# A change to a kernel

A Trainium2 kernel in raw Bass for eight cores. Each change is traced through the code before it is run; then its result is given, and at the end why.

## The inputs

From the reference program:

~~~python
D_MODEL = 1024
BATCH = 4
SEQ = 8192
DEPTH = 1
MIX_WIDTH = D_MODEL
ATTN_WIDTH = MIX_WIDTH // 2
SSM_WIDTH = MIX_WIDTH - ATTN_WIDTH
HEAD_DIM = 64
N_HEADS = ATTN_WIDTH // HEAD_DIM
DILATED_BRANCHES = ((128, 1), (512, 4), (2048, 16))
BLOCK = 128
SSM_GROUP = 16
N_SSM_GROUPS = SSM_WIDTH // SSM_GROUP
STATE_DIM = 64
D_FF = 2816
IN_WIDTH = 3 * ATTN_WIDTH + SSM_WIDTH
NORM_EPS = 1e-6
DT_MIN = 1e-3
DT_MAX = 1e-1
def setup_inputs(seed: int = 0) -> dict:
    key = jax.random.key(seed)
    ks = jax.random.split(key, 24)
    f32 = jnp.float32
    L = DEPTH
    def nrm(k, shape, scale):
        return jax.random.normal(k, shape, f32) * scale
    def gain(k):
        return 1.0 + 0.05 * jax.random.normal(k, (L, D_MODEL), f32)
    n_idx = jnp.arange(STATE_DIM, dtype=f32)
    a_re = -0.5 + 0.01 * jax.random.normal(ks[9], (L, N_SSM_GROUPS, STATE_DIM), f32)
    a_im = math.pi * n_idx + 0.01 * jax.random.normal(ks[10], (L, N_SSM_GROUPS, STATE_DIM), f32)
    log_dt = jax.random.uniform(ks[11], (L, N_SSM_GROUPS), f32,
                                math.log(DT_MIN), math.log(DT_MAX))
    return {
        "x": jax.random.normal(ks[0], (BATCH, SEQ, D_MODEL), f32),
        "ffn1_pre_g": gain(ks[1]),
        "ffn1_w_in": nrm(ks[2], (L, D_MODEL, 2 * D_FF), D_MODEL ** -0.5),
        "ffn1_w_out": nrm(ks[3], (L, D_FF, D_MODEL), D_FF ** -0.5),
        "ffn1_post_g": gain(ks[4]),
        "mix_pre_g": gain(ks[5]),
        "w_mix_in": nrm(ks[6], (L, D_MODEL, IN_WIDTH), D_MODEL ** -0.5),
        "a_re": a_re,
        "a_im": a_im,
        "log_dt": log_dt,
        "b_re": nrm(ks[12], (L, N_SSM_GROUPS, STATE_DIM, SSM_GROUP), (2 * SSM_GROUP) ** -0.5),
        "b_im": nrm(ks[13], (L, N_SSM_GROUPS, STATE_DIM, SSM_GROUP), (2 * SSM_GROUP) ** -0.5),
        "c_re": nrm(ks[14], (L, N_SSM_GROUPS, SSM_GROUP, STATE_DIM), (2 * STATE_DIM) ** -0.5),
        "c_im": nrm(ks[15], (L, N_SSM_GROUPS, SSM_GROUP, STATE_DIM), (2 * STATE_DIM) ** -0.5),
        "d_skip": nrm(ks[16], (L, SSM_WIDTH), 1.0),
        "w_glu": nrm(ks[17], (L, SSM_WIDTH, SSM_WIDTH), SSM_WIDTH ** -0.5),
        "b_glu": nrm(ks[18], (L, SSM_WIDTH), 0.01),
        "w_mix_out": nrm(ks[19], (L, MIX_WIDTH, D_MODEL), MIX_WIDTH ** -0.5),
        "mix_post_g": gain(ks[20]),
        "ffn2_pre_g": gain(ks[21]),
        "ffn2_w_in": nrm(ks[22], (L, D_MODEL, 2 * D_FF), D_MODEL ** -0.5),
        "ffn2_w_out": nrm(ks[23], (L, D_FF, D_MODEL), D_FF ** -0.5),
        "ffn2_post_g": gain(ks[7]),
    }
~~~

## The kernel

This version passes the check below. Parts that the changes do not touch are left out, as marked.

~~~python
import numpy as np
from contextlib import ExitStack
import concourse.bass as bass
import concourse.mybir as mybir
from concourse.bass_utils import run_bass_kernel_spmd
F32 = mybir.dt.float32
BF16 = mybir.dt.bfloat16
AF = mybir.ActivationFunctionType
ALU = mybir.AluOpType
D = 1024
DFF = 2816
NF = DFF // 128
SEQ = 8192
HALF = 4096
T = 512
NT_ALL = SEQ // T
NT_OWN = HALF // T
EPS = 1e-6
NCORES = 8
# ... lines 20 to 23 left out
def dview(t, c0, nchunks, t0, ntok):
    return t[c0 * 128:(c0 + nchunks) * 128, t0:t0 + ntok].rearrange("(c p) t -> p c t", p=128)
def build():
    nc = bass.Bass("TRN2", target_bir_lowering=False)
    def ext(name, shape, dt=F32):
        return nc.dram_tensor(name, shape, dt, kind="ExternalInput").ap()
    def internal(name, shape, dt):
        return nc.dram_tensor(name, shape, dt, kind="Internal").ap()
    xT = ext("xT", [D, SEQ])
    gains = ext("gains", [128, 48])
    w1_in = ext("ffn1_w_in", [D, 2 * DFF])
    w1_out = ext("ffn1_w_out", [DFF, D])
    w2_in = ext("ffn2_w_in", [D, 2 * DFF])
    w2_out = ext("ffn2_w_out", [DFF, D])
# ... lines 38 to 45 stand in the diff
    ssm_v_d = ext("ssm_v", [128, 16])
    swap_d = ext("swapm", [128, 128])
    w_glu = ext("w_glu", [512, 512])
    sel_d = ext("sel", [128, 64 * 128])
    selT_d = ext("selT", [128, 64 * 128])
    cmask_d = ext("cmask", [128, 128])
    dstk_d = ext("dstk", [128, 32])
    w_mix_out = ext("w_mix_out", [D, D])
# ... lines 54 to 59 stand in the diff
        def sem(name):
            return gs.enter_context(nc.semaphore(name))
        ones = nc.alloc_sbuf_tensor("ones", [128, 128], BF16)
        gsb = nc.alloc_sbuf_tensor("gsb", [128, 48], F32)
        ghalf = nc.alloc_sbuf_tensor("ghalf", [128, 48], F32)
        s_ones, s_gsb, s_ghalf = sem("s_ones"), sem("s_gsb"), sem("s_ghalf")
        def gcol(tile_, gi, c):
            return tile_[:, gi * 8 + c:gi * 8 + c + 1]
# ... lines 68 to 79 left out
        def ffn_phase(nm, src, tiles, w_in, w_out, g_pre, g_post, store_x, next_g, store_h):
            n = len(tiles)
            nstore = [sum(1 for t in tiles[:i] if t[1] is not None) for i in range(n + 1)]
            with ExitStack() as st:
                def S(name, shape, dt):
                    return st.enter_context(nc.sbuf_tensor(nm + name, shape, dt))
                def PS(name):
                    return st.enter_context(nc.psum_tensor(nm + name, [128, T], F32))
# ... lines 88 to 105 left out
                s_win = [[sem("%s_win%d%d" % (nm, h, b)) for b in range(NB)] for h in range(2)]
                s_wout = [sem("%s_wout%d" % (nm, b)) for b in range(2)]
                s_x, s_xacc, s_st = sem(nm + "_x"), sem(nm + "_xacc"), sem(nm + "_st")
                s_sth = [sem("%s_sth%d" % (nm, i)) for i in range(2)]
                pe_g, pe_u, pe_y = sem(nm + "_pe_g"), sem(nm + "_pe_u"), sem(nm + "_pe_y")
                pe_sa, pe_sb = sem(nm + "_pe_sa"), sem(nm + "_pe_sb")
                act_g, act_y = sem(nm + "_act_g"), sem(nm + "_act_y")
                act_ra, act_rb = sem(nm + "_act_ra"), sem(nm + "_act_rb")
                dve_m, dve_qa, dve_qb = sem(nm + "_dve_m"), sem(nm + "_dve_qa"), sem(nm + "_dve_qb")
                dve_rc, dve_n, dve_r, dve_h = sem(nm + "_dve_rc"), sem(nm + "_dve_n"), sem(nm + "_dve_r"), sem(nm + "_dve_h")
# ... lines 116 to 134 left out
                def engines(block):
                    @block.gpsimd
                    def _(e):
                        wv = w_in.rearrange("(k p) f -> p k f", p=128)
                        for b in range(NB):
                            for h in range(2):
                                c0 = h * DFF + b * fb
# ... lines 142 to 362 left out
        def ssm_persist(st):
            def S(name, shape, dt):
                return st.enter_context(nc.sbuf_tensor("s2" + name, shape, dt))
# ... lines 366 to 370 left out
        def inproj_phase(W):
# ... lines 372 to 374 left out
            with ExitStack() as st:
                def S(name, shape, dt):
                    return st.enter_context(nc.sbuf_tensor("ip" + name, shape, dt))
                def PS(name):
                    return st.enter_context(nc.psum_tensor("ip" + name, [128, T], F32))
                wmi = S("w", [128, 8, 2048], BF16)
                hin = [S("h%d" % i, [128, 8, T], BF16) for i in range(2)]
                stg = [S("stg%d" % i, [128, 16, T], BF16) for i in range(2)]
                pp = [PS("p%d" % i) for i in range(4)]
# ... lines 384 to 400 left out
                s_w = [sem("ip_w%d" % b) for b in range(4)]
                s_h = [sem("ip_h%d" % i) for i in range(2)]
                s_st = [sem("ip_st%d" % i) for i in range(2)]
                s_par, s_idb = sem("ip_par"), sem("ip_idb")
                pe_p = sem("ip_pe_p")
                act_p, dve_p = sem("ip_act_p"), sem("ip_dve_p")
                g_dve, g_act, g_pe, g_bd = sem("g_dve"), sem("g_act"), sem("g_pe"), sem("g_bd")
                are, aim, ldt = prm[:, 0:32], prm[:, 32:64], prm[:, 64:96]
                dt_, lr, li, mag, angs, angc, m_, t1, t2, t3, wr, wi = [t[:] for t in tmpv]
                K0 = 7
                params = [(sv, ssm_v_d), (W["swp"], swap_d), (idf, ident_d), (prm, ssm_a_d),
                          (bab, ssm_b_d.rearrange("p (a g c) -> p a g c", a=2, g=32)),
# ... lines 413 to 418 stand in the diff
                PER = 5
                CH = {}
                def pw(k):
                    return POWr[:, K0 + k, :], POWi[:, K0 + k, :]
                def gen_dve(e):
                    cnt = 0
                    def go(ins):
                        nonlocal cnt
                        cnt += 1
                        ins.then_inc(g_dve, 1)
                        e.wait_ge(g_dve, cnt)
                    def tt(o, a, b, op):
# ... lines 431 to 578 left out
                def gen_act(e):
                    e.wait_ge(s_par, 16 * len(params))
                    e.activation(out=dt_, in_=ldt, func=AF.Exp).then_inc(g_act, 1)
# ... lines 582 to 584 left out
                    e.activation(out=mag, in_=lr, func=AF.Exp).then_inc(g_act, 1)
# ... lines 586 to 589 left out
                    for g in range(32):
                        yield
                        e.wait_ge(g_pe, g + 1)
                        e.activation(out=Bdec[:, g, :], in_=psF[:, 0:128], func=AF.Copy).then_inc(g_bd, 1)
# ... lines 594 to 622 left out
                def engines(block):
                    @block.gpsimd
                    def _(e):
# ... lines 626 to 628 left out
                        for b in range(4):
                            e.dma_start(out=wmi[:, :, b * 512:(b + 1) * 512], in_=wv[:, :, b * 512:(b + 1) * 512]).then_inc(s_w[b], 16)
                        e.wait_ge(s_idb, 32)
                    @block.sync
                    def _(e):
                        for t, d in params:
                            e.dma_start(out=t[:], in_=d).then_inc(s_par, 16)
                        for ti in range(NT_ALL):
                            if ti >= 2:
                                e.wait_ge(pe_p, first[ti - 1])
                            e.dma_start(out=hin[ti % 2][:], in_=dview(h2T, 0, 8, ti * T, T)).then_inc(s_h[ti % 2], 16)
                    @block.vector
                    def _(e):
                        gen = gen_dve(e)
                        m = 0
                        for ti in range(NT_ALL):
                            sl = ti % 2
                            for cc in range(c_lo(ti), 16):
# ... lines 647 to 653 stand in the diff
                                    else:
                                        e.tensor_copy(out=stg[sl][:, cc, :], in_=pp[m % 4][:]).then_inc(dve_p, 1)
                                m += 1
                                advance(gen, PER)
                        advance(gen, 1 << 30)
                    @block.scalar
                    def _(e):
                        gen = gen_act(e)
                        m = 0
                        for ti in range(NT_ALL):
                            sl = ti % 2
                            for cc in range(c_lo(ti), 16):
# ... lines 666 to 672 stand in the diff
                                    else:
                                        e.activation(out=stg[sl][:, cc, :], in_=pp[m % 4][:], func=AF.Copy).then_inc(act_p, 1)
                                m += 1
# ... lines 676 to 686 stand in the diff
                        m = 0
                        for ti in range(NT_ALL):
                            sl = ti % 2
                            e.wait_ge(s_h[sl], 16 * (ti // 2 + 1))
                            for cc in range(c_lo(ti), 16):
                                if m >= 4:
# ... lines 693 to 700 stand in the diff
                        advance(gen, 1 << 30)
# ... lines 702 to 876 stand in the diff
            with ExitStack() as st:
                def S(name, shape, dt):
                    return st.enter_context(nc.sbuf_tensor("s2" + name, shape, dt))
                def PS(name):
                    return st.enter_context(nc.psum_tensor("s2" + name, [128, T], F32))
                sel = S("sel", [128, 64, 128], BF16)
# ... lines 883 to 887 left out
                uT = S("uT", [128, SEQ], BF16)
# ... lines 889 to 895 left out
                s_sel, s_u, s_so = sem("s2_sel"), sem("s2_u"), sem("s2_so")
                pe_a, pe_y = sem("s2_pe_a"), sem("s2_pe_y")
                act_v, dve_v = sem("s2_act_v"), sem("s2_dve_v")
                act_y, dve_y = sem("s2_act_y"), sem("s2_dve_y")
                dve_R, dve_t = sem("s2_dve_R"), sem("s2_dve_t")
                act_g, dve_g, pe_g = sem("s2_act_g"), sem("s2_dve_g"), sem("s2_pe_g")
# ... lines 902 to 934 left out
                def engines(block):
# ... lines 936 to 946 left out
                    def _(e):
# ... lines 948 to 954 left out
                        for q in range(4):
                            e.wait_ge(s_u, 16 * (q + 1))
                            for pr in range(4):
                                for m, kind, ab, hf, i in items(q, pr):
# ... lines 959 to 962 left out
                                    if kind == "U":
                                        for s_ in range(8):
                                            ins = e.matmul(pt[:], lhsT=sel[:, gm * 8 + s_, :], rhs=uv[:, hf * 8:(hf + 1) * 8, s_, :], start=(s_ == 0), stop=(s_ == 7))
# ... lines 966 to 1095 left out
        def outproj_phase():
            with ExitStack() as st:
                def S(name, shape, dt):
                    return st.enter_context(nc.sbuf_tensor("op" + name, shape, dt))
# ... lines 1100 to 1117 left out
                def engines(block):
# ... lines 1119 to 1124 left out
                    def _(e):
                        for ti in range(NT_OWN):
                            sl = ti % 2
# ... lines 1128 to 1134 left out
                    def _(e):
                        for b in range(2):
                            e.wait_ge(s_w[b], 16)
                        for ti in range(NT_OWN):
                            sl = ti % 2
                            e.wait_ge(s_c[sl], 16 * (ti // 2 + 1))
                            for j in range(8):
# ... lines 1142 to 1144 left out
                                for k in range(8):
                                    ins = e.matmul(pY[m % 2][:], lhsT=wmo[:, k, j * 128:(j + 1) * 128], rhs=cin[sl][:, k, :], start=(k == 0), stop=(k == 7))
                                ins.then_inc(pe_y, 1)
# ... lines 1148 to 1150 left out
                            for c in range(8):
                                ins = e.matmul(pS[:], lhsT=ones[:], rhs=sq[:, c, :], start=(c == 0), stop=(c == 7))
                            ins.then_inc(pe_s, 1)
                    @block.scalar
                    def _(e):
                        for ti in range(NT_OWN):
                            for j in range(8):
# ... lines 1158 to 1161 left out
                                e.activation(out=ysb[:, j, :], in_=pY[m % 2][:], func=AF.Copy).then_inc(act_y, 1)
                            e.wait_ge(act_y, 8 * (ti + 1))
                            e.activation(out=sq[:], in_=ysb[:], func=AF.Square).then_inc(act_q, 1)
                            e.wait_ge(pe_s, ti + 1)
                            e.activation(out=rstd[:], in_=pS[:], func=AF.Sqrt, bias=EPS, scale=1.0 / D).then_inc(act_r, 1)
                            e.wait_ge(dve_o, 8 * (ti + 1))
                            e.dma_start(out=dview(x2T, 0, 8, ti * T, T), in_=xin[ti % 2][:]).then_inc(s_st[ti % 2], 16)
                        for sl in range(2):
                            e.wait_ge(s_st[sl], 16 * (NT_OWN // 2))
                    @block.vector
                    def _(e):
                        for ti in range(NT_OWN):
                            sl = ti % 2
                            e.wait_ge(act_r, ti + 1)
                            e.reciprocal(out=rstd[:], in_=rstd[:]).then_inc(dve_r, 1)
                            e.wait_ge(dve_r, ti + 1)
                            e.wait_ge(s_x[sl], 16 * (ti // 2 + 1))
                            for c in range(8):
# ... lines 1180 to 1182 left out
                                e.tensor_tensor(out=xin[sl][:, c, :], in0=xin[sl][:, c, :], in1=ysb[:, c, :], op=ALU.add).then_inc(dve_o, 1)
        dve_g2 = sem("s2_dve_rtmp")
# ... lines 1185 to 1200 left out
def make_inputs(inputs):
    x = np.asarray(inputs["x"], dtype=np.float32)
    g = np.zeros((128, 48), np.float32)
    for i, k in enumerate(["ffn1_pre_g", "ffn1_post_g", "mix_pre_g", "mix_post_g", "ffn2_pre_g", "ffn2_post_g"]):
        g[:, i * 8:(i + 1) * 8] = np.asarray(inputs[k], np.float32)[0].reshape(8, 128).T
    common = {
        "gains": g,
        "ffn1_w_in": np.ascontiguousarray(inputs["ffn1_w_in"][0], dtype=np.float32),
        "ffn1_w_out": np.ascontiguousarray(inputs["ffn1_w_out"][0], dtype=np.float32),
# ... lines 1210 to 1227 stand in the diff
    a_re = np.asarray(inputs["a_re"], f32)[0]
    a_im = np.asarray(inputs["a_im"], f32)[0]
    ldt = np.asarray(inputs["log_dt"], f32)[0]
    ssm_a = np.zeros((128, 96), f32)
    ssm_a[:, 0:32] = np.tile(a_re.T, (2, 1))
    ssm_a[:, 32:64] = np.tile(a_im.T, (2, 1))
# ... lines 1234 to 1236 left out
    ssm_b = np.stack([np.concatenate([b_re, b_im], 0), np.concatenate([b_im, b_re], 0)], axis=1)
    c_re = np.asarray(inputs["c_re"], f32)[0].transpose(2, 0, 1)
    c_im = np.asarray(inputs["c_im"], f32)[0].transpose(2, 0, 1)
    ssm_c = np.stack([np.concatenate([c_re, c_im], 0), np.concatenate([c_im, c_re], 0)], axis=1)
# ... lines 1241 to 1252 left out
    common.update({"sel": selm.reshape(128, -1), "selT": selTm.reshape(128, -1), "cmask": cmask, "dstk": dstk})
    ssm_v = np.zeros((128, 16), f32)
    ssm_v[:, 0:4] = np.asarray(inputs["d_skip"], f32)[0].reshape(4, 128).T
    ssm_v[:, 4:8] = np.asarray(inputs["b_glu"], f32)[0].reshape(4, 128).T
    ssm_v[:64, 8] = 1.0
    ssm_v[64:, 8] = -1.0
    ssm_v[:, 9] = -ssm_v[:, 8]
    swapm = np.zeros((128, 128), f32)
    swapm[np.arange(128), (np.arange(128) + 64) % 128] = 1.0
    common.update({"ssm_a": ssm_a, "ssm_b": np.ascontiguousarray(ssm_b.reshape(128, -1)),
# ... lines 1263 to 1269 stand in the diff
        xt = np.zeros((D, SEQ), np.float32)
        if hf == 0:
            xt[:, HALF:] = x[b, :HALF].T
        else:
# ... lines 1274 to 1280 stand in the diff
    nc = build()
    in_maps = make_inputs(inputs)
    res = run_bass_kernel_spmd(nc, in_maps, core_ids=list(range(NCORES)))
    out = np.zeros((4, SEQ, D), np.float32)
    for c in range(NCORES):
        b, hf = c // 2, c % 2
        out[b, hf * HALF:(hf + 1) * HALF] = res.results[c]["outT"].T
    return out
~~~

## The check

Each version is built for the chip and then run in the instruction-level simulator with its race detector on. The run must end, and the outputs must be finite and agree with the reference within bounds. A version can fail by a data race, a semaphore race, a deadlock, NaN or inf, wrong values, a read of memory that it has not written, or a refusal by the build. The simulator fills memory that was never written with NaN and refuses most reads of bytes that still belong to an earlier tile.

## Change 1, to the kernel above

~~~diff
--- before.py
+++ after.py
@@ -38,8 +38,7 @@
     outT = nc.dram_tensor("outT", [D, HALF], F32, kind="ExternalOutput").ap()
     w_mix_in = ext("w_mix_in", [D, 2048])
     ident_d = ext("ident", [128, 128])
-    atab_d = ext("atab", [128, 24 * 256])
-    btab_d = ext("btab", [128, 24 * 128])
+    base_d = ext("base", [128, 512])
     ssm_a_d = ext("ssm_a", [128, 96])
     ssm_b_d = ext("ssm_b", [128, 2 * 32 * 16])
     ssm_c_d = ext("ssm_c", [128, 2 * 32 * 16])
@@ -54,6 +53,8 @@
     x1T = internal("x1T", [D, HALF], F32)
     qkvuT = internal("qkvuT", [2048, SEQ], BF16)
     catT = internal("catT", [D, HALF], BF16)
+    vtokd = internal("vtokd", [4, SEQ - 2048, 128], BF16)
+    rdT = internal("rdT", [8, HALF], F32)
     x2T = internal("x2T", [D, HALF], F32)
     h2T = internal("h2T", [D, SEQ], BF16)
     with ExitStack() as gs:
@@ -413,6 +414,8 @@
                           (cab, ssm_c_d.rearrange("p (a g c) -> p a g c", a=2, g=32)), (cmask, cmask_d), (dstk, dstk_d)]
                 def c_lo(ti):
                     return 0 if ti >= NT_OWN else (4 if ti >= 4 else 12)
+                def landed(ti):
+                    return sum(1 if t < 4 else 6 for t in range(ti % 2, ti + 1, 2))
                 first = [0]
                 for ti in range(NT_ALL):
                     first.append(first[-1] + 16 - c_lo(ti))
@@ -647,7 +650,7 @@
                                 if m % 2 == 1:
                                     e.wait_ge(pe_p, m + 1)
                                     if ti >= 2:
-                                        e.wait_ge(s_st[sl], 16 * (ti // 2))
+                                        e.wait_ge(s_st[sl], 16 * landed(ti - 2))
                                     if cc >= 12:
                                         e.tensor_copy(out=stg[sl][:, cc, :].rearrange("p (s j) -> p s j", s=8),
                                                       in_=pp[m % 4][:].rearrange("p (j s) -> p s j", s=8)).then_inc(dve_p, 1)
@@ -666,7 +669,7 @@
                                 if m % 2 == 0:
                                     e.wait_ge(pe_p, m + 1)
                                     if ti >= 2:
-                                        e.wait_ge(s_st[sl], 16 * (ti // 2))
+                                        e.wait_ge(s_st[sl], 16 * landed(ti - 2))
                                     if cc >= 12:
                                         e.activation(out=stg[sl][:, cc, :].rearrange("p (s j) -> p s j", s=8),
                                                      in_=pp[m % 4][:].rearrange("p (j s) -> p s j", s=8), func=AF.Copy).then_inc(act_p, 1)
@@ -676,11 +679,16 @@
                                 advance(gen, PER)
                             e.wait_ge(act_p, first[ti + 1] // 2)
                             e.wait_ge(dve_p, first[ti + 1] // 2)
-                            e.dma_start(out=dview(qkvuT, c_lo(ti), 16 - c_lo(ti), ti * T, T),
-                                        in_=stg[sl][:, c_lo(ti):16, :]).then_inc(s_st[sl], 16)
+                            if ti >= 4:
+                                e.dma_start(out=dview(qkvuT, c_lo(ti), 8 - c_lo(ti), ti * T, T),
+                                            in_=stg[sl][:, c_lo(ti):8, :]).then_inc(s_st[sl], 16)
+                                for hp in range(4):
+                                    e.dma_start(out=vtokd[hp, ti * T - 2048:ti * T - 2048 + T, :].rearrange("(a p) c -> p a c", p=128),
+                                                in_=stg[sl][:, 8:12, hp * 128:(hp + 1) * 128]).then_inc(s_st[sl], 16)
+                            e.dma_start(out=dview(qkvuT, 12, 4, ti * T, T), in_=stg[sl][:, 12:16, :]).then_inc(s_st[sl], 16)
                         advance(gen, 1 << 30)
-                        e.wait_ge(s_st[0], 16 * 8)
-                        e.wait_ge(s_st[1], 16 * 8)
+                        e.wait_ge(s_st[0], 16 * landed(14))
+                        e.wait_ge(s_st[1], 16 * landed(15))
                     @block.tensor
                     def _(e):
                         gen = gen_pe(e)
@@ -693,8 +701,11 @@
                                     e.wait_ge(act_p if m % 2 == 0 else dve_p, (m - 4) // 2 + 1)
                                 e.wait_ge(s_w[cc // 4], 16)
                                 for k in range(8):
-                                    ins = e.matmul(pp[m % 4][:], lhsT=wmi[:, k, cc * 128:(cc + 1) * 128], rhs=hin[sl][:, k, :],
-                                                   start=(k == 0), stop=(k == 7))
+                                    if 8 <= cc < 12:
+                                        lhsT, rhs = hin[sl][:, k, (cc - 8) * 128:(cc - 7) * 128], wmi[:, k, 1024:1536]
+                                    else:
+                                        lhsT, rhs = wmi[:, k, cc * 128:(cc + 1) * 128], hin[sl][:, k, :]
+                                    ins = e.matmul(pp[m % 4][:], lhsT=lhsT, rhs=rhs, start=(k == 0), stop=(k == 7))
                                 ins.then_inc(pe_p, 1)
                                 m += 1
                                 advance(gen, PER)
@@ -702,175 +713,226 @@
         def attn_phase():
             KW = SEQ - 2048
             BR = (1, 4, 16)
+            NU = 192
             with ExitStack() as st:
                 def S(name, shape, dt):
                     return st.enter_context(nc.sbuf_tensor("at" + name, shape, dt))
                 ident = S("ident", [128, 128], BF16)
-                atab = S("atab", [128, 24, 2, 128], F32)
-                btab = S("btab", [128, 24, 128], F32)
-                qT = S("qT", [128, HALF], BF16)
-                kT = S("kT", [128, KW], BF16)
-                vT = S("vT", [128, KW], BF16)
-                vtok = S("vtok", [128, 48, 2, 128], BF16)
-                acc = S("acc", [128, 2, HALF], F32)
-                sb = [S("sb%d" % i, [128, 2, 128], F32) for i in range(3)]
-                pT = [S("pT%d" % i, [128, 2, 128], BF16) for i in range(3)]
-                rd = S("rd", [128, T], F32)
-                ao = S("ao", [128, HALF], BF16)
-                psS = [st.enter_context(nc.psum_tensor("ats%d" % i, [128, 4, 128], F32)) for i in range(3)]
+                base = S("base", [128, 512], F32)
+                tab = [S("tab%d" % i, [128, 512], BF16) for i in range(3)]
+                qz = [[S("q%d%d" % (h, i), [128, HALF], BF16) for i in range(2)] for h in range(2)]
+                kT = [S("k%d" % i, [128, KW], BF16) for i in range(2)]
+                vt = [S("v%d" % i, [128, 48, 256], BF16) for i in range(2)]
+                acc = [S("acc%d" % i, [128, HALF], F32) for i in range(3)]
+                pT = [S("p%d" % i, [128, 1024], BF16) for i in range(3)]
+                den = S("den", [128, 32], F32)
+                rd = S("rd", [128, HALF // 2], F32)
+                psS = [st.enter_context(nc.psum_tensor("ats%d" % i, [128, 1024], F32)) for i in range(3)]
                 psO = [st.enter_context(nc.psum_tensor("ato%d" % i, [128, 512], F32)) for i in range(2)]
-                psT = [st.enter_context(nc.psum_tensor("att%d" % i, [128, 8, 128], BF16)) for i in range(2)]
-                s_c, s_id, s_vo = sem("at_c"), sem("at_id"), sem("at_vo")
-                s_q, s_k, s_v, s_ao = sem("at_q"), sem("at_k"), sem("at_v"), sem("at_ao")
-                pe_t, pe_s, pe_o = sem("at_pe_t"), sem("at_pe_s"), sem("at_pe_o")
-                act_t, act_e = sem("at_act_t"), sem("at_act_e")
-                dve_t, dve_b, dve_a, dve_z = sem("at_dve_t"), sem("at_dve_b"), sem("at_dve_a"), sem("at_dve_z")
-                LAG = 2
-                def blocks(d):
-                    return [(h2, r_, n_) for h2 in range(2) for r_ in range(d) for n_ in range(16 // d, 48 // d)]
+                s_id = sem("at_id")
+                s_base = sem("at_base")
+                s_q = [sem("at_q%d" % i) for i in range(2)]
+                s_k = [sem("at_k%d" % i) for i in range(2)]
+                s_v = [sem("at_v%d" % i) for i in range(2)]
+                s_dn, s_rw, s_rb = sem("at_dn"), sem("at_rw"), sem("at_rb")
+                s_ao = [sem("at_ao%d" % i) for i in range(3)]
+                z_dve, z_pool = sem("at_z_dve"), sem("at_z_pool")
+                pe_s, pe_o, act_e = sem("at_pe_s"), sem("at_pe_o"), sem("at_act_e")
+                dve_a, dve_rc, dve_z = sem("at_dve_a"), sem("at_dve_rc"), sem("at_dve_z")
+                dve_t = sem("at_dve_t")
+                units = []
+                for hp in range(4):
+                    for br, d in enumerate(BR):
+                        for h2 in range(2):
+                            if d == 16:
+                                units += [(hp, br, h2, (2 * v, 2 * v + 1), 1) for v in range(8)]
+                            else:
+                                units += [(hp, br, h2, (r,), n) for r in range(d) for n in range(16 // d, 48 // d, 4)]
+                def parts(res):
+                    if len(res) == 1:
+                        r = res[0]
+                        return [(r, 0, 0, 0, 2), (r, 1, 256, 1, 2), (r, 2, 512, 2, 2), (r, 3, 768, 3, 1), (r, -1, 896, 0, 1)]
+                    out = []
+                    for x, r in enumerate(res):
+                        out += [(r, 0, 512 * x, 0, 2), (r, 1, 512 * x + 256, 1, 1), (r, -1, 512 * x + 384, 0, 1)]
+                    return out
+                def slope8(g):
+                    h = (g // 6) * 2 + g % 2
+                    return 8.0 * 2.0 ** -(h + 1) * BR[(g // 2) % 3]
+                def last_unit(j):
+                    return (j // 2) * 48 + 32 + (j % 2) * 8 + 7
+                def rows_of(j):
+                    return slice(64, 128) if j % 2 == 0 else slice(0, 64)
+                def loads(nv):
+                    return sum((1, 4, 3)[k % 3] for k in range(nv % 2, nv + 1, 2))
                 @nc_block(nc)
                 def engines(block):
                     @block.gpsimd
                     def _(e):
                         e.dma_start(out=ident[:], in_=ident_d).then_inc(s_id, 16)
-                        e.memset(vtok[:, :, 0, 64:128], 1.0).then_inc(s_vo, 1)
-                        e.memset(vtok[:, :, 1, 0:64], 1.0).then_inc(s_vo, 1)
+                        for sl in range(2):
+                            e.memset(vt[sl][:, :, 0:64], 1.0).then_inc(z_pool, 1)
+                            e.memset(vt[sl][:, :, 192:256], 1.0).then_inc(z_pool, 1)
+                        def fetch(j):
+                            dr = 0 if j % 2 == 0 else 64
+                            e.wait_ge(dve_a, last_unit(j) + 1)
+                            e.dma_start(out=den[:], in_=acc[j % 3][dr:dr + 1, :].rearrange("o (p c) -> o p c", p=128)).then_inc(s_dn, 16)
+                        fetch(0)
+                        for j in range(8):
+                            rows = rows_of(j)
+                            e.wait_ge(dve_rc, j + 1)
+                            e.dma_start(out=rdT[j:j + 1, :].rearrange("o (p c) -> (o p) c", p=128), in_=den[:]).then_inc(s_rw, 16)
+                            e.wait_ge(s_rw, 16 * (j + 1))
+                            for hf in range(2):
+                                if j >= 1 or hf:
+                                    e.wait_ge(dve_z, 2 * j + hf)
+                                e.dma_start(out=rd[rows, :], in_=rdT[j:j + 1, hf * 2048:hf * 2048 + 2048].to_broadcast([64, 2048])).then_inc(s_rb, 16)
+                            if j + 1 < 8:
+                                fetch(j + 1)
+                            e.wait_ge(dve_z, 2 * (j + 1))
+                            e.dma_start(out=catT[j * 64:j * 64 + 64, :], in_=acc[j % 3][rows, :]).then_inc(s_ao[j % 3], 16)
+                        for sl in range(3):
+                            e.wait_ge(s_ao[sl], 16 * len(range(sl, 8, 3)))
                     @block.sync
                     def _(e):
-                        e.dma_start(out=atab[:], in_=atab_d.rearrange("p (a b c) -> p a b c", a=24, b=2)).then_inc(s_c, 16)
-                        e.dma_start(out=btab[:], in_=btab_d.rearrange("p (a c) -> p a c", a=24)).then_inc(s_c, 16)
-                        for hp in range(4):
-                            if hp >= 1:
-                                e.wait_ge(pe_s, 192 * hp)
-                            e.dma_start(out=qT[:], in_=qkvuT[hp * 128:(hp + 1) * 128, HALF:SEQ]).then_inc(s_q, 16)
-                            e.dma_start(out=kT[:], in_=qkvuT[512 + hp * 128:512 + (hp + 1) * 128, 2048:SEQ]).then_inc(s_k, 16)
-                            if hp >= 1:
-                                e.wait_ge(pe_t, 36 * hp)
-                            e.dma_start(out=vT[:], in_=qkvuT[1024 + hp * 128:1024 + (hp + 1) * 128, 2048:SEQ]).then_inc(s_v, 16)
+                        def load_qk(hp):
+                            sl = hp % 2
+                            if hp >= 2:
+                                e.wait_ge(pe_s, 48 * (hp - 1))
+                            e.dma_start(out=kT[sl][:], in_=qkvuT[512 + hp * 128:512 + (hp + 1) * 128, 2048:SEQ]).then_inc(s_k[sl], 16)
+                            for h2 in range(2):
+                                e.dma_start(out=qz[h2][sl][h2 * 64:h2 * 64 + 64, :],
+                                            in_=qkvuT[hp * 128 + h2 * 64:hp * 128 + h2 * 64 + 64, HALF:SEQ]).then_inc(s_q[sl], 16)
+                        e.dma_start(out=base[:], in_=base_d).then_inc(s_base, 16)
+                        load_qk(0)
+                        for nv in range(12):
+                            hp, d = nv // 3, BR[nv % 3]
+                            if nv >= 2:
+                                e.wait_ge(pe_o, 16 * (nv - 1))
+                            src = vtokd[hp].rearrange("(n p r) c -> n r p c", n=48 // d, r=d)
+                            if d == 4:
+                                for r in range(d):
+                                    e.dma_start(out=vt[nv % 2][:, r:45 + r:d, 64:192], in_=src[:, r].rearrange("n p c -> p n c")).then_inc(s_v[nv % 2], 16)
+                            elif d == 16:
+                                for n in range(3):
+                                    e.dma_start(out=vt[nv % 2][:, 16 * n:16 * n + 16, 64:192], in_=src[n].rearrange("r p c -> p r c")).then_inc(s_v[nv % 2], 16)
+                            else:
+                                e.dma_start(out=vt[nv % 2][:, :, 64:192], in_=src[:, 0].rearrange("n p c -> p n c")).then_inc(s_v[nv % 2], 16)
+                            if nv % 3 == 1 and hp + 1 < 4:
+                                load_qk(hp + 1)
                     @block.tensor
                     def _(e):
-                        e.wait_ge(s_id, 16)
-                        nb = 0
-                        for hp in range(4):
-                            for br, d in enumerate(BR):
-                                nblk = 48 // d
-                                e.wait_ge(s_v, 16 * (hp + 1))
-                                for g4 in range(12):
-                                    gi = (hp * 3 + br) * 12 + g4
-                                    if gi >= 2:
-                                        e.wait_ge(act_t if g4 % 2 == 0 else dve_t, 2 * ((gi - 2) // 2 + 1))
-                                    for j in range(4):
-                                        blk = g4 * 4 + j
-                                        s0 = blk // nblk + d * 128 * (blk % nblk)
-                                        ins = e.transpose(psT[g4 % 2][:, j, :], vT[:, s0:s0 + 127 * d + 1:d], ident[:])
-                                    ins.then_inc(pe_t, 1)
-                                e.wait_ge(s_q, 16 * (hp + 1))
-                                e.wait_ge(s_k, 16 * (hp + 1))
-                                bl = blocks(d)
-                                for idx in range(len(bl) + LAG):
-                                    if idx < len(bl):
-                                        h2, r_, n_ = bl[idx]
-                                        g = nb + idx
-                                        rows = slice(h2 * 64, h2 * 64 + 64)
-                                        qb = r_ + d * 128 * n_ - 2048
-                                        if g >= 3:
-                                            e.wait_ge(dve_b, g - 2)
-                                        for hh in range(2):
-                                            k0 = r_ + d * 128 * (n_ - 1 + hh)
-                                            ins = e.matmul(psS[g % 3][:, hh, :], lhsT=kT[rows, k0:k0 + 127 * d + 1:d],
-                                                           rhs=qT[rows, qb:qb + 127 * d + 1:d], start=True, stop=True)
-                                        ins.then_inc(pe_s, 1)
-                                    if idx >= LAG:
-                                        h2, r_, n_ = bl[idx - LAG]
-                                        g = nb + idx - LAG
-                                        if idx == LAG:
-                                            e.wait_ge(s_vo, 2)
-                                            e.wait_ge(act_t, 12 * (hp * 3 + br + 1))
-                                            e.wait_ge(dve_t, 12 * (hp * 3 + br + 1))
-                                        e.wait_ge(act_e, g + 1)
-                                        if g >= 2:
-                                            e.wait_ge(dve_a, g - 1)
-                                        for hh in range(2):
-                                            ins = e.matmul(psO[g % 2][:, 0:128], lhsT=vtok[:, r_ * nblk + n_ - 1 + hh, h2, :], rhs=pT[g % 3][:, hh, :],
-                                                           start=(hh == 0), stop=(hh == 1))
-                                        ins.then_inc(pe_o, 1)
-                                nb += len(bl)
+                        def scores(u):
+                            hp, br, h2, res, n0 = units[u]
+                            d, sl = BR[br], hp % 2
+                            if u >= 3:
+                                e.wait_ge(act_e, u - 2)
+                            if u == 0:
+                                e.wait_ge(s_id, 16)
+                                e.wait_ge(z_dve, 2)
+                            if u == 48:
+                                e.wait_ge(z_dve, 4)
+                            if u % 48 == 0:
+                                e.wait_ge(s_k[sl], 16 * (hp // 2 + 1))
+                                e.wait_ge(s_q[sl], 32 * (hp // 2 + 1))
+                            if u % 8 == 0:
+                                e.wait_ge(dve_t, u // 8 + 1)
+                            tb = tab[u // 8 % 3][:]
+                            cp = bass.AP(tb.tensor, tb.offset, [list(tb.ap[0]), [0, 2], [1, 256]])
+                            ps = parts(res)
+                            for bank in range(2):
+                                edge = len(res) == 2 or (bank == 1 and n0 == 16 // d)
+                                e.matmul(psS[u % 3][:, bank * 512:bank * 512 + 512], lhsT=ident[:], rhs=tb if edge else cp,
+                                         start=True, stop=False, skip_group_check=True)
+                                mine = [p for p in ps if p[2] // 512 == bank]
+                                for p in mine:
+                                    r, kb, c0, qi, nq = p
+                                    k0 = r + d * 128 * (n0 + kb)
+                                    q0 = r + d * 128 * (n0 + qi) - 2048
+                                    w = nq * 128
+                                    ins = e.matmul(psS[u % 3][:, c0:c0 + w], lhsT=kT[sl][:, k0:k0 + 127 * d + 1:d],
+                                                   rhs=qz[h2][sl][:, q0:q0 + (w - 1) * d + 1:d], start=False, stop=p is mine[-1], skip_group_check=True)
+                            ins.then_inc(pe_s, 1)
+                        def values(u):
+                            hp, br, h2, res, n0 = units[u]
+                            d, nv = BR[br], hp * 3 + br
+                            e.wait_ge(act_e, u + 1)
+                            if u >= 2:
+                                e.wait_ge(dve_a, u - 1)
+                            if u == 0:
+                                e.wait_ge(z_pool, 4)
+                            if u % 16 == 0:
+                                e.wait_ge(s_v[nv % 2], 16 * loads(nv))
+                            ps = parts(res)
+                            for i, (r, kb, c0, qi, nq) in enumerate(ps):
+                                o0 = qi * 128 + (256 * (c0 // 512) if len(res) == 2 else 0)
+                                w = nq * 128
+                                ins = e.matmul(psO[u % 2][:, o0:o0 + w], lhsT=vt[nv % 2][:, (n0 + kb) * d + r, h2 * 128:h2 * 128 + 128], rhs=pT[u % 3][:, c0:c0 + w],
+                                               start=(i == 0), stop=(i == len(ps) - 1), skip_group_check=True)
+                            ins.then_inc(pe_o, 1)
+                        LAG = 2
+                        for u in range(NU + LAG):
+                            if u < NU:
+                                scores(u)
+                            if u >= LAG:
+                                values(u - LAG)
                     @block.scalar
                     def _(e):
-                        nb = 0
-                        for hp in range(4):
-                            for br, d in enumerate(BR):
-                                e.wait_ge(s_vo, 2)
-                                for g4 in range(0, 12, 2):
-                                    e.wait_ge(pe_t, (hp * 3 + br) * 12 + g4 + 1)
-                                    if g4 == 0 and nb:
-                                        e.wait_ge(pe_o, nb)
-                                    e.activation(out=vtok[:, g4 * 4:g4 * 4 + 4, 0, 0:64], in_=psT[0][:, 0:4, 0:64], func=AF.Copy).then_inc(act_t, 1)
-                                    e.activation(out=vtok[:, g4 * 4:g4 * 4 + 4, 1, 64:128], in_=psT[0][:, 0:4, 64:128], func=AF.Copy).then_inc(act_t, 1)
-                                for g in range(nb, nb + 64):
-                                    e.wait_ge(dve_b, g + 1)
-                                    if g >= 3:
-                                        e.wait_ge(pe_o, g - 2)
-                                    e.activation(out=pT[g % 3][:], in_=sb[g % 3][:], func=AF.Exp, scale=0.125).then_inc(act_e, 1)
-                                nb += 64
-                            e.wait_ge(dve_z, 32 * (hp + 1))
-                            e.dma_start(out=catT[hp * 128:(hp + 1) * 128, :], in_=ao[:]).then_inc(s_ao, 16)
-                        e.wait_ge(s_ao, 64)
+                        for u in range(NU):
+                            e.wait_ge(pe_s, u + 1)
+                            if u >= 3:
+                                e.wait_ge(pe_o, u - 2)
+                            e.activation(out=pT[u % 3][:], in_=psS[u % 3][:], func=AF.Exp, scale=0.125).then_inc(act_e, 1)
                     @block.vector
                     def _(e):
-                        e.wait_ge(s_c, 32)
-                        nb = 0
-                        nz = 0
-                        for hp in range(4):
-                            for br, d in enumerate(BR):
-                                e.wait_ge(s_vo, 2)
-                                for g4 in range(1, 12, 2):
-                                    e.wait_ge(pe_t, (hp * 3 + br) * 12 + g4 + 1)
-                                    if g4 == 1 and nb:
-                                        e.wait_ge(pe_o, nb)
-                                    e.tensor_copy(out=vtok[:, g4 * 4:g4 * 4 + 4, 0, 0:64], in_=psT[1][:, 0:4, 0:64]).then_inc(dve_t, 1)
-                                    e.tensor_copy(out=vtok[:, g4 * 4:g4 * 4 + 4, 1, 64:128], in_=psT[1][:, 0:4, 64:128]).then_inc(dve_t, 1)
-                                bl = blocks(d)
-                                for idx in range(len(bl) + LAG):
-                                    if idx < len(bl):
-                                        h2, r_, n_ = bl[idx]
-                                        g = nb + idx
-                                        tix = (hp * 2 + h2) * 3 + br
-                                        e.wait_ge(pe_s, g + 1)
-                                        if g >= 3:
-                                            e.wait_ge(act_e, g - 2)
-                                        if n_ == 16 // d:
-                                            e.tensor_tensor(out=sb[g % 3][:, 0, :], in0=psS[g % 3][:, 0, :], in1=btab[:, tix, :], op=ALU.add)
-                                            e.tensor_tensor(out=sb[g % 3][:, 1, :], in0=psS[g % 3][:, 1, :], in1=atab[:, tix, 1, :], op=ALU.add).then_inc(dve_b, 1)
-                                        else:
-                                            e.tensor_tensor(out=sb[g % 3][:], in0=psS[g % 3][:, 0:2, :], in1=atab[:, tix, :, :], op=ALU.add).then_inc(dve_b, 1)
-                                    if idx >= LAG:
-                                        h2, r_, n_ = bl[idx - LAG]
-                                        g = nb + idx - LAG
-                                        qb = r_ + d * 128 * n_ - 2048
-                                        e.wait_ge(pe_o, g + 1)
-                                        if g >= 1:
-                                            e.wait_ge(dve_a, g)
-                                        a = acc[:, h2, qb:qb + 127 * d + 1:d]
-                                        if br == 0:
-                                            e.tensor_copy(out=a, in_=psO[g % 2][:, 0:128]).then_inc(dve_a, 1)
-                                        else:
-                                            e.tensor_tensor(out=a, in0=a, in1=psO[g % 2][:, 0:128], op=ALU.add).then_inc(dve_a, 1)
-                                nb += len(bl)
-                            e.wait_ge(dve_a, nb)
-                            if hp >= 1:
-                                e.wait_ge(s_ao, 16 * hp)
-                            for tt in range(NT_OWN):
-                                ts_ = slice(tt * T, (tt + 1) * T)
-                                if nz:
-                                    e.wait_ge(dve_z, nz)
-                                e.reciprocal(out=rd[0:64, :], in_=acc[64:128, 0, ts_]).then_inc(dve_z, 1)
-                                e.wait_ge(dve_z, nz + 1)
-                                e.tensor_tensor(out=ao[0:64, ts_], in0=acc[0:64, 0, ts_], in1=rd[0:64, :], op=ALU.mult).then_inc(dve_z, 1)
-                                e.reciprocal(out=rd[64:128, :], in_=acc[0:64, 1, ts_]).then_inc(dve_z, 1)
-                                e.wait_ge(dve_z, nz + 3)
-                                e.tensor_tensor(out=ao[64:128, ts_], in0=acc[64:128, 1, ts_], in1=rd[64:128, :], op=ALU.mult).then_inc(dve_z, 1)
-                                nz += 4
+                        for sl in range(2):
+                            e.memset(qz[0][sl][64:128, :], 0.0).then_inc(z_dve, 1)
+                            e.memset(qz[1][sl][0:64, :], 0.0).then_inc(z_dve, 1)
+                        e.wait_ge(s_base, 16)
+                        def table(g):
+                            e.tensor_scalar(out=tab[g % 3][:], in0=base[:], scalar1=slope8(g), scalar2=None, op0=ALU.mult).then_inc(dve_t, 1)
+                        table(0)
+                        table(1)
+                        todo = {}
+                        for j in range(8):
+                            todo[last_unit(j) + 2] = (j, 0)
+                            todo[last_unit(j) + 6] = (j, 1)
+                            todo[last_unit(j) + 9] = (j, 2)
+                        def norm(j, step):
+                            rows = rows_of(j)
+                            if step == 0:
+                                e.wait_ge(s_dn, 16 * (j + 1))
+                                e.reciprocal(out=den[:], in_=den[:]).then_inc(dve_rc, 1)
+                            else:
+                                hf = step - 1
+                                a = acc[j % 3][rows, hf * 2048:hf * 2048 + 2048]
+                                e.wait_ge(s_rb, 16 * (2 * j + hf + 1))
+                                e.tensor_tensor(out=a, in0=a, in1=rd[rows, :], op=ALU.mult).then_inc(dve_z, 1)
+                        for u in range(NU + 12):
+                            if u < NU:
+                                hp, br, h2, res, n0 = units[u]
+                                d, j = BR[br], 2 * hp + h2
+                                e.wait_ge(pe_o, u + 1)
+                                if u % 8 == 0 and br == 0 and j >= 3:
+                                    e.wait_ge(s_ao[j % 3], 16 * (j // 3))
+                                if u % 8 == 0 and br >= 1:
+                                    e.wait_ge(dve_a, u)
+                                if d == 16:
+                                    a = acc[j % 3][:].rearrange("p (i r) -> p r i", r=16)[:, res[0]:res[0] + 2, :]
+                                    o = psO[u % 2][:].rearrange("p (r i) -> p r i", r=2)
+                                else:
+                                    q0 = res[0] + d * 128 * n0 - 2048
+                                    a = acc[j % 3][:, q0:q0 + 511 * d + 1:d]
+                                    o = psO[u % 2][:]
+                                if br == 0:
+                                    e.tensor_copy(out=a, in_=o).then_inc(dve_a, 1)
+                                else:
+                                    e.tensor_tensor(out=a, in0=a, in1=o, op=ALU.add).then_inc(dve_a, 1)
+                                if u % 8 == 0 and u // 8 + 2 < NU // 8:
+                                    e.wait_ge(pe_s, u)
+                                    table(u // 8 + 2)
+                            if u in todo:
+                                norm(*todo[u])
         def ssm_phase(W):
             sv, swp, idf, idb, wglu = W["sv"], W["swp"], W["idf"], W["idb"], W["wglu"]
             Bdec, Cdec, Toep, PR8, SPI8 = W["Bdec"], W["Cdec"], W["Toep"], W["PR8"], W["SPI8"]
@@ -1210,18 +1272,13 @@
         "ffn2_w_in": np.ascontiguousarray(inputs["ffn2_w_in"][0], dtype=np.float32),
         "ffn2_w_out": np.ascontiguousarray(inputs["ffn2_w_out"][0], dtype=np.float32),
     }
-    slopes = 2.0 ** (-8.0 * np.arange(1, 9) / 8.0)
     cc = np.arange(128)[:, None]
     ii = np.arange(128)[None, :]
-    atab = np.zeros((128, 24, 2, 128), np.float32)
-    for h in range(8):
-        for br, d in enumerate((1, 4, 16)):
-            for hh in range(2):
-                steps = 128 + ii - (hh * 128 + cc)
-                valid = (steps >= 0) & (steps <= 128)
-                atab[:, h * 3 + br, hh, :] = np.where(valid, -slopes[h] * d * steps * 8.0, -240000.0)
-    btab_first = np.full((128, 24, 128), -240000.0, np.float32)
-    btab_second = np.ascontiguousarray(atab[:, :, 0, :])
+    far = -float(2 ** 23)
+    own = np.where(ii >= cc, -(ii - cc), far).astype(np.float32)
+    before = np.where(ii <= cc, -(128 + ii - cc), far).astype(np.float32)
+    base_second = np.concatenate([own, before, own, before], axis=1)
+    base_first = np.concatenate([own, before, own, np.full((128, 128), far, np.float32)], axis=1)
     common["w_mix_in"] = np.ascontiguousarray(inputs["w_mix_in"][0], dtype=np.float32)
     common["ident"] = np.eye(128, dtype=np.float32)
     f32 = np.float32
@@ -1263,7 +1320,6 @@
                    "ssm_c": np.ascontiguousarray(ssm_c.reshape(128, -1)), "ssm_v": ssm_v, "swapm": swapm,
                    "w_glu": np.ascontiguousarray(inputs["w_glu"][0], dtype=f32)})
     common["w_mix_out"] = np.ascontiguousarray(inputs["w_mix_out"][0], dtype=np.float32)
-    common["atab"] = atab.reshape(128, -1)
     in_maps = []
     for c in range(NCORES):
         b, hf = c // 2, c % 2
@@ -1274,7 +1330,7 @@
             xt[:, :] = x[b].T
         m = dict(common)
         m["xT"] = xt
-        m["btab"] = (btab_first if hf == 0 else btab_second).reshape(128, -1)
+        m["base"] = base_first if hf == 0 else base_second
         in_maps.append(m)
     return in_maps
 def kernel(**inputs):
~~~

### Trace

1. The diff, hunk by hunk.
 - DRAM: `atab`/`btab` give way to `base` [128,512]; `vtokd` [4,6144,128] bf16 and `rdT` [8,4096] f32 are added.
 - In-projection: `landed()` gives the new `s_st` counts. Chunks 8..11 swap matmul operands, so V comes out token-major. Each tile issues one or six stores.
 - Attention is rewritten: 192 units; `psS` has 3 slots of two banks, `psO` 2 of one; `tab`, `acc` and `pT` have 3 slots; `qz`, `kT` and `vt` have 2. The bias goes through an identity matmul, and normalisation goes through `den`, `rdT` and `rd`.
 - Host: `base_first`/`base_second` replace the tables.

2. `landed`. Tiles 0..3 issue one store; later ones issue 1 + 4 + 1 = 6. landed(14) = 1+1+6·6 = 38, as is landed(15). At ti=4 the wait is 16·landed(2) = 32, from tiles 0 and 2. At ti=6 it is 16·8. Could tile ti's own stores help meet its wait? They follow `e.wait_ge(dve_p, first[ti + 1] // 2)` and the matching `act_p`, so not. Counts per tile are 4, 12 and 16, all even, so the halves hold.

3. V by token. `lhsT = hin[sl][:, k, (cc-8)*128...]`, `rhs = wmi[:, k, 1024:1536]` gives 128 tokens × 512 channels, one bank. `s_w[cc // 4]` is `s_w[2]`, exactly columns 1024:1536. The store maps token (a p) and channels hp*128 to `vtokd[hp]`; ti=4 starts at 0, ti=15 ends at 6144. `qkvuT` V rows lose their writer, and the new attention no longer reads them. Queries from 4096 and keys from 2048 are still stored.

4. Space. PSUM: 3·2 + 2 = 8 banks, exactly full. SBUF bytes: 256 + 2048 + 3072 + 32768 + 24576 + 49152 + 49152 + 6144 + 128 + 8192 = 175488, against 142080 before. Globals add 640. Limit about 208 KiB, leaving about 36,700 for whatever `ssm_persist` holds. Its declarations are left out, so the total cannot be formed; this stays a residual risk.

5. Units. Each (hp, br, h2) has 8: d=1 n=16,20..44; d=4 four residues × n=4,8; d=16 eight pairs. g = u//8 = hp*6+br*2+h2, which `slope8` decodes properly. Last unit of j=0 is 39, of j=1 47, of j=7 191.

6. Scores. For u=0, bank 0 is key block 16 on queries 16,17, then block 17 on 17,18: own, before, own, before. Bank 1 is block 18 on 18,19, block 19 on 19, then block 15 on query 16: own, before, own, edge. That is `base`; non-edge banks repeat its first 256 columns through `cp`, and every d=16 bank uses `tb`. The 3-D `rhs` against a 2-D output has a precedent in `rhs=uv[:, hf * 8:(hf + 1) * 8, s_, :]`. Distances are integers to 128 times powers of two, exact in bf16. The smallest mask is 2^23/32·0.125 = 32768, so exp gives 0. A first-half core masks only the block before its start, and every query keeps itself. The identity matmul with `start=True` covers all 512 columns before the additions.

7. Is contracting 128 rows right for one head? `qz[h2]` has zeros in the other 64 rows: memsets count 2 for slot 0, 4 for slot 1, awaited at u=0 and u=48. Query DMAs fill the other rows; `s_q` is awaited at 32 per load. Largest indices: d=16 query r+255·16 ≤ 4095, key r+4096+2032 ≤ 6143.

8. Values in one bank with one `start`. Unit 0 writes columns 0..255 first and clears the bank's bits. Next, 128..383 adds on its first half and overwrites on the second; then 256..511, 384..511 and 0..127. The Trainium skill's PSUM page says a matmul without first_mm adds where the bit is set and overwrites where clear, by column for a given quadrant. Every output covers all 128 partitions, so sums come out right. For d=16 the second residue begins at column 256 and works likewise.

9. V slots. Index (n0+kb)*d+r agrees with `r:45+r:d` (12 blocks) for d=4 and `16n:16n+16` for d=16. DMAs are 1, 4, 3, as `loads` counts; loads(2) = 4. Reload nv waits for pe_o ≥ 16(nv-1), after the previous slot user has finished. Head 0 gives denominator rows 0..63 and values 64..127; head 1 reversed. `dr` and `rows_of` agree. Ones sit in columns the DMAs never touch, and PE waits `z_pool` ≥ 4.

10. Pipeline. scores(u) waits act_e ≥ u-2, exp waits pe_o ≥ u-2, values(u) waits dve_a ≥ u-1: each releases the exact slot. PE runs scores two ahead of values, within three slots. Table u//8+2 replaces the table of group u//8-1 after pe_s ≥ u; at u=8, table 3 overwrites table 0 after units 0..7. scores(16) needs table 2, made at DVE trip 0. `load_qk(2)` needs pe_s ≥ 48, already implied by nv=4's pe_o ≥ 48. No cycle.

11. Accumulation. Columns inside one group of 8 are disjoint; a later branch waits dve_a ≥ u. The d=16 view position r+16i meets `psO` column r*256+i. A VectorE read-after-write without a wait or an explicit drain is unsafe on that engine, and these waits supply the order.

12. Normalisation. j=0: fetch needs dve_a ≥ 40; reciprocal at trip 41; halves at 45 and 48. The Pool queue waits `s_rw` before reading `rdT`, which orders DRAM. The second broadcast waits dve_z ≥ 1, so `rd` is free. fetch(1) needs dve_a ≥ 48, reached before trip 49. `den` is rewritten only after `s_rw`. Does the late output store starve VectorE? j=3 starts at u=56 and needs store 0, which follows fetch(1) and dve_z ≥ 2 at trip 48. j=5 at u=104 needs store 2: dve_a ≥ 96 and dve_z ≥ 6 at trip 96. j=7 at u=152 needs store 4: dve_a ≥ 144, dve_z ≥ 10 at trip 144. All come earlier. The last norm is at 200, inside 204.

13. Operand legality. Casting stores acc→`catT` and ident are issued from gpsimd, as casts require. The multiply has both SBUF inputs on the same partitions. `den[:]` is [128,32] while its source view is [1,128,32]: equal elements, partition only in dim 0; whether the builder accepts the extra unit dim is not shown. An exp read across two banks is allowed by the advanced-details page.

14. No ordering or arithmetic fault was found. The riskiest access is the shared `psO` bank with one `start=(i == 0)`, closed by per-column bits and `dve_a`. Remaining doubts are unseen persistent SBUF and the unit-dim DMA shape. The forecast is that it passes.

Verdict before the run: it passes the check (chance of passing: 78 in 100).

### Result

The version passed the check. It also gave the right result on a Trainium2 chip.

## Why change 1 passed

A near version failed with a data race:

~~~text
RaceCondition: Serialization hazard (Pool instruction with Q7 core 4 writing SBUF partitions 64-79 then Pool instruction with Q7 core 0 writing SBUF partitions 64-79): the earlier instruction is Pool instruction #42 and engine Pool is only synchronized with Pool instructions through #37 when the current instruction issues; two Q7 cores both reading, or both writing, the same 16 SBUF partitions at the same time can corrupt data and hang the Pool engine (seen on trn2 hardware). Make the Pool engine wait for the earlier instruction's completion before it issues the current one.
Earlier instruction:
[cut]
~~~

From that version to this one (the hunks that bear on the fault; 2 others are left out):

~~~diff
--- before.py
+++ after.py
@@ -774,13 +774,11 @@
                             e.memset(vt[sl][:, :, 0:64], 1.0).then_inc(z_pool, 1)
                             e.memset(vt[sl][:, :, 192:256], 1.0).then_inc(z_pool, 1)
-                        e.memset(qz[0][1][64:128, :], 0.0).then_inc(z_pool, 1)
-                        e.memset(qz[1][1][0:64, :], 0.0).then_inc(z_pool, 1)
+                        def fetch(j):
+                            dr = 0 if j % 2 == 0 else 64
+                            e.wait_ge(dve_a, last_unit(j) + 1)
+                            e.dma_start(out=den[:], in_=acc[j % 3][dr:dr + 1, :].rearrange("o (p c) -> o p c", p=128)).then_inc(s_dn, 16)
+                        fetch(0)
                         for j in range(8):
                             rows = rows_of(j)
-                            dr = 0 if j % 2 == 0 else 64
-                            e.wait_ge(dve_a, last_unit(j) + 1)
-                            if j >= 1:
-                                e.wait_ge(s_rw, 16 * j)
-                            e.dma_start(out=den[:], in_=acc[j % 3][dr:dr + 1, :].rearrange("o (p c) -> o p c", p=128)).then_inc(s_dn, 16)
                             e.wait_ge(dve_rc, j + 1)
                             e.dma_start(out=rdT[j:j + 1, :].rearrange("o (p c) -> (o p) c", p=128), in_=den[:]).then_inc(s_rw, 16)
@@ -832,5 +832,5 @@
                                 e.wait_ge(z_dve, 2)
                             if u == 48:
-                                e.wait_ge(z_pool, 6)
+                                e.wait_ge(z_dve, 4)
                             if u % 48 == 0:
                                 e.wait_ge(s_k[sl], 16 * (hp // 2 + 1))
@@ -861,5 +861,5 @@
                                 e.wait_ge(dve_a, u - 1)
                             if u == 0:
-                                e.wait_ge(z_pool, 6)
+                                e.wait_ge(z_pool, 4)
                             if u % 16 == 0:
                                 e.wait_ge(s_v[nv % 2], 16 * loads(nv))
@@ -886,6 +886,7 @@
                     @block.vector
                     def _(e):
-                        e.memset(qz[0][0][64:128, :], 0.0).then_inc(z_dve, 1)
-                        e.memset(qz[1][0][0:64, :], 0.0).then_inc(z_dve, 1)
+                        for sl in range(2):
+                            e.memset(qz[0][sl][64:128, :], 0.0).then_inc(z_dve, 1)
+                            e.memset(qz[1][sl][0:64, :], 0.0).then_inc(z_dve, 1)
                         e.wait_ge(s_base, 16)
                         def table(g):
~~~

The easiest place to break was the set of Pool memsets at the head of the gpsimd block. Pool compute instructions are not ordered among themselves across Q7 cores, and cores are counted from the operand's start partition.

In the near version the Pool queue also held `e.memset(qz[0][1][64:128, :], 0.0)`, whose start is partition 64. There core 0 writes partitions 64-79. The full-height `vt` memsets before it, such as `e.memset(vt[sl][:, :, 192:256], 1.0)`, start at partition 0, so core 4 writes 64-79. The message names exactly this: core 4, then core 0, both writing 64-79, with Pool synchronized only through #37 against #42. The later instruction is that `qz` memset, the only printed Pool memset that starts at partition 64; the earlier one is one of the `vt` memsets before it. The bytes differ; the hazard is two cores on the same 16 partitions.

The passing version moves both `qz` memsets to VectorE, as `e.memset(qz[0][sl][64:128, :], 0.0).then_inc(z_dve, 1)`. Pool keeps four memsets that all start at partition 0 and write different bytes, so each core meets only its own partitions and needs no wait between them. The counts follow: `z_dve` reaches 4, awaited at `u == 48`, and `z_pool` reaches 4, awaited in `values(0)`. The rule comes from the message; the Trainium skill's GPSIMD page states that consecutive Pool instructions are not a barrier between Q7 cores.

The trace in hindsight. The forecast was right, but no step examined how neighbouring Pool memsets map to Q7 cores, the hazard the near version met. Step 9 only checked that the ones columns stay clear of the DMAs and that `z_pool` reaches 4; step 7 counted the `qz` memsets without asking why the engine that runs them matters.

Steps 8, 10, 11 and 12 close the other main risks with correct counts. 

The result settles step 4's space doubt, which rested on the left-out `ssm_persist` declarations, and step 13's doubt about the `[1,128,32]` source view of `den`: both were accepted.

To carry over. When Pool compute instructions are added or moved, compare the start partitions of neighbours with no completion wait between them: different starts can put two Q7 cores on the same 16 partitions, even when the bytes are disjoint.
